# A change to a kernel

A Trainium2 kernel in Tile for eight cores. Each change is traced through the code before it is run; then its result is given, and at the end why.

## The inputs

From the reference program:

~~~python
D_MODEL = 1024
BATCH = 1
SEQ = 1024
DEPTH = 1
DEC_BATCH = 1
DEC_SEQ = 1024
PAST_LEN = 128
MIX_W = D_MODEL
POOL_W = MIX_W // 2
N_POOL = 4
POOL_GROUP = POOL_W // N_POOL
POOL_WINDOWS = (2, 4, 8, 16)
HEAD_DIM = 64
N_HEADS = (MIX_W - POOL_W) // HEAD_DIM
N_KV = 2
GROUP = N_HEADS // N_KV
Q_W = N_HEADS * HEAD_DIM
KV_W = N_KV * HEAD_DIM
IN_W = POOL_W + Q_W + 2 * KV_W
AX_DIM = HEAD_DIM // 2
ROPE_THETA = 10000.0
GRID_W = 64
Q_BLOCK = 128
D_FF = ((8 * D_MODEL // 3 + 255) // 256) * 256
PLE_DIM = 256
EPS = 1e-6
kernel_name = "hybrid_pool_gqa_axial_encoder"
_drawn_inputs = setup_float32
def setup_float32(seed: int = 0) -> dict:
    key = jax.random.key(0)
    ks = jax.random.split(key, 24)
    f32 = jnp.float32
    def nrm(k, shape, scale):
        return jax.random.normal(k, shape, f32) * scale
    def gain(k, shape):
        return 1.0 + 0.05 * jax.random.normal(k, shape, f32)
    return {
        "x_prompt": nrm(ks[0], (BATCH, SEQ, D_MODEL), 1.0),
        "x_sample": nrm(ks[1], (DEC_BATCH, DEC_SEQ, D_MODEL), 1.0),
        "p_prompt": nrm(ks[2], (DEPTH, BATCH, SEQ, PLE_DIM), 1.0),
        "p_sample": nrm(ks[3], (DEPTH, DEC_BATCH, DEC_SEQ, PLE_DIM), 1.0),
        "ln_mix_pre": gain(ks[4], (DEPTH, D_MODEL)),
        "ln_mix_post": gain(ks[5], (DEPTH, D_MODEL)),
        "w_in": nrm(ks[6], (DEPTH, D_MODEL, IN_W), D_MODEL ** -0.5),
        "pool_w": nrm(ks[7], (DEPTH, N_POOL, POOL_GROUP, POOL_GROUP), POOL_GROUP ** -0.5),
        "pool_scale": gain(ks[8], (DEPTH, POOL_W)),
        "q_norm": gain(ks[9], (DEPTH, HEAD_DIM)),
        "k_norm": gain(ks[10], (DEPTH, HEAD_DIM)),
        "w_out": nrm(ks[11], (DEPTH, MIX_W, D_MODEL), MIX_W ** -0.5),
        "ln_ffn_pre": gain(ks[12], (DEPTH, D_MODEL)),
        "ln_ffn_post": gain(ks[13], (DEPTH, D_MODEL)),
        "w_gate": nrm(ks[14], (DEPTH, D_MODEL, D_FF), D_MODEL ** -0.5),
        "w_up": nrm(ks[15], (DEPTH, D_MODEL, D_FF), D_MODEL ** -0.5),
        "w_down": nrm(ks[16], (DEPTH, D_FF, D_MODEL), D_FF ** -0.5),
        "w_ple_proj": nrm(ks[17], (DEPTH, PLE_DIM, D_MODEL), PLE_DIM ** -0.5),
        "w_ple_gate": nrm(ks[18], (DEPTH, D_MODEL, D_MODEL), D_MODEL ** -0.5),
        "b_ple_gate": nrm(ks[19], (DEPTH, D_MODEL), 0.02),
    }
def setup_float32(seed=0):
    import zlib
    import numpy as np
    out = dict(_drawn_inputs(seed))
    spreads = {}
    factors = {'q_norm': 8.0, 'k_norm': 8.0, 'b_ple_gate': 29.053}
    for name, (base, spread) in spreads.items():
        noise = np.random.default_rng([zlib.crc32(name.encode()), seed]).standard_normal(out[name].shape)
        drawn = base * np.exp(spread * noise) if base else spread * noise
        out[name] = __import__('jax').numpy.asarray(drawn.astype(out[name].dtype))
    for name, factor in factors.items():
        out[name] = (out[name] * factor).astype(out[name].dtype)
    return out
def setup_inputs():
    return {k: jnp.asarray(v).astype(jnp.bfloat16) for k, v in setup_float32(0).items()}
~~~

## The kernel

This version passes the check below. Parts that the changes do not touch are left out, as marked.

~~~python
import contextlib
import numpy as np
import concourse.bass as bass
import concourse.tile as tile
from concourse import mybir
from concourse.kernels.custom_comms.operand import DstId, remote_transfer
from concourse.libnrt import PhysicalAddress, get_dma_mask_from_physical, logical_to_physical_core_id
BF = mybir.dt.bfloat16
F16 = mybir.dt.float16
F32 = mybir.dt.float32
ALU = mybir.AluOpType
ACT = mybir.ActivationFunctionType
AX = mybir.AxisListType
_SHARD = ("core_a", "core_b", "hbm")
EPS = 1e-6
WINDOWS = (2, 4, 8, 16)
MSCALE = 256.0
# ... lines 18 to 22 left out
def _tables():
# ... lines 24 to 36 left out
    for g, w in enumerate(WINDOWS):
        lo = np.clip(t - w // 2, 0, 1023)
        hi = np.clip(t + (w - 1 - w // 2), 0, 1023)
        cnt[:, g, :] = (1.0 / (hi - lo + 1)).reshape(8, 128)
# ... lines 41 to 46 left out
def kernel(tc, ins, outs):
# ... lines 48 to 52 left out
    ones_d = nc.inline_tensor(np.full((1, 4096), MSCALE, np.float16), name="ones_tab")
    id16_d = nc.inline_tensor(np.eye(128, dtype=np.float16), name="ident_tab")
    xs = [ins["x_prompt"], ins["x_sample"]]
    ps = [ins["p_prompt"], ins["p_sample"]]
    w_in, w_out = ins["w_in"][0], ins["w_out"][0]
    w_gate, w_up, w_down = ins["w_gate"][0], ins["w_up"][0], ins["w_down"][0]
    w_pg, w_pp = ins["w_ple_gate"][0], ins["w_ple_proj"][0]
    ET = mybir.EngineType
    pid = nc.partition_id()
    with contextlib.ExitStack() as stack, (
        tc.sbuf_pool(name="wr", bufs=8)) as wr, (
        tc.sbuf_pool(name="cst", bufs=1)) as cst, (
        tc.sbuf_pool(name="act", bufs=1)) as act, (
        tc.sbuf_pool(name="tmp", bufs=2)) as tmp, (
# ... lines 67 to 69 left out
        p1 = ph1.enter_context(tc.sbuf_pool(name="p1", bufs=1))
        def pbank(shape, dt=F32, tag="st", bufs=3):
            return ps_pool.tile(shape, dt, name="ps_" + tag, tag=tag, bufs=bufs)
        def pbig(shape, dt=F32):
            return ps_pool.tile(shape, dt, name="ps_s", tag="s", bufs=2)
        warm = cst.tile([128, 512], BF, name="warm")
        nc.vector.memset(warm[:], 0.0)
        wps = pbig([128, 2, 512])
        for i in range(9):
            nc.tensor.matmul(wps[:, 0, :], lhsT=warm[:, 0:128], rhs=warm[:], start=True, stop=True)
        nc.scalar.preload_act_table(ACT.Exp)
        x_sb = act.tile([128, 2, 1024], BF, name="x_sb")
        for t in range(2):
            nc.sync.dma_start(out=x_sb[:, t, :], in_=xs[t][0, bass.ds(pid * 128, 128), :])
        id16 = cst.tile([128, 128], F16, name="id16")
        nc.scalar.dma_start(out=id16[:], in_=id16_d[:, :])
        g8 = cst.tile([8, 2, 128], BF, name="g8")
        nc.scalar.dma_start(out=g8[:, 0, :], in_=ins["ln_mix_pre"][0].rearrange("(a b) -> a b", a=8))
        qkn = cst.tile([128, 2, 64], BF, name="qkn")
        nc.scalar.dma_start(out=qkn[:, 0, :], in_=ins["k_norm"][0].partition_broadcast(128))
        rope = cst.tile([128, 128], F32, name="rope")
        nc.scalar.dma_start(out=rope[:], in_=rope_d[bass.ds(pid * 128, 128), :])
        nc.scalar.dma_start(out=qkn[:, 1, :], in_=ins["q_norm"][0].partition_broadcast(128))
        xh_sb = tmp.tile([128, 1024], BF, name="xh_sb", tag="h", bufs=2)[0:32, :]
        why = "pid is in range(8)"
        left = nc.s_assert_within((pid > 0) * (pid * 128 - 8), 0, 1016, skip_runtime_bounds_check_because=why)
        right = nc.s_assert_within((pid < 7) * (pid * 128 + 128), 0, 1016, skip_runtime_bounds_check_because=why)
        for t in range(2):
            nc.gpsimd.dma_start(out=xh_sb[t * 16:t * 16 + 8, :], in_=xs[t][0, bass.ds(left, 8), :])
            nc.gpsimd.dma_start(out=xh_sb[t * 16 + 8:t * 16 + 16, :], in_=xs[t][0, bass.ds(right, 8), :])
        hmask = cst.tile([32, 1], F32, name="hmask")
        nc.gpsimd.dma_start(out=hmask[:], in_=mask_d[bass.ds(pid * 32, 32), :])
        def wtile(src, ncols, pool=None, bufs=None):
            pool = pool or wr
            t_ = pool.tile([128, 4096], BF, name="wr", tag="wr")
            v = t_[:, 0:src.shape[1] * ncols].rearrange("p (a n) -> p a n", n=ncols)
            d = nc.sync.dma_start(out=v, in_=src)
# ... lines 107 to 144 stand in the diff
            return tmp.tile([128, 2], F32, name="ss", tag="ss", bufs=6)
        def square(src, acc, parts=128):
# ... lines 147 to 153 stand in the diff
            v = vtile()
            nc.vector.tensor_scalar(out=v[:, 0:1], in0=ss[:, 0:1], scalar1=1.0 / 1024, scalar2=eps, op0=ALU.mult, op1=ALU.add)
            nc.vector.scalar_tensor_tensor(out=v[:, 1:2], in0=ss[:, 1:2], scalar=1.0 / 1024, in1=v[:, 0:1], op0=ALU.mult, op1=ALU.add)
            return v[:, 1:2]
        hT = p1.tile([128, 8, 2, 144], F16, name="hT")
        gT = cst.tile([128, 2, 8], F32, name="gT")
        def gain_T(i):
            pg8 = pbank([128, 8], BF, tag="o", bufs=1)
            nc.tensor.transpose(pg8[:], g8[:, i, :], idb[0:8, 0:8])
            nc.vector.tensor_copy(gT[:, i, :], pg8[:])
        def x_T(t):
            pt = pbank([128, 8, 128], BF)
            for k in range(8):
                nc.tensor.transpose(pt[:, k, :], x_sb[:, t, k * 128:(k + 1) * 128], idb[:])
            for hf in range(2):
                ks = slice(hf * 4, hf * 4 + 4)
                nc.vector.tensor_tensor(out=hT[:, ks, t, 8:136], in0=pt[:, ks, :], in1=gT[:, 0, ks].unsqueeze(2).to_broadcast([128, 4, 128]), op=ALU.mult)
        gain_T(0)
        ssx = sstile()
        for t in range(2):
            x_T(t)
            square(x_sb[:, t, :], ssx[:, t:t + 1])
        epsx = cst.tile([128, 2], F32, name="epsx")
        vx = vtile()[:, 0:2]
        nc.vector.tensor_scalar(out=vx, in0=ssx[:], scalar1=1.0 / 1024, scalar2=EPS, op0=ALU.mult, op1=ALU.add)
        nc.vector.tensor_scalar(out=epsx[:], in0=vx, scalar1=EPS, scalar2=None, op0=ALU.mult)
        rx = power(vx, n=2)
        def table(i, sc):
            C = cst.tile([128, 64], F32, name=f"C{i}")
            S = cst.tile([128, 64], F32, name=f"S{i}")
            gn = qkn[:, i, :]
            nc.vector.scalar_tensor_tensor(out=C[:], in0=gn, scalar=sc, in1=rope[:, 0:64], op0=ALU.mult, op1=ALU.mult)
            gp = gn.rearrange("p (i two) -> p i two", two=2)
            Sv = S[:].rearrange("p (i two) -> p i two", two=2)
            rv = rope[:, 64:128].rearrange("p (i two) -> p i two", two=2)
            for a in range(2):
                nc.vector.scalar_tensor_tensor(out=Sv[:, :, a], in0=gp[:, :, 1 - a], scalar=sc, in1=rv[:, :, a], op0=ALU.mult, op1=ALU.mult)
            return C, S
        def rope_square(src, na, nb):
            n = na * nb
            sq = tmp.tile([128, 512], F32, name="sq", tag="t2k", bufs=4)
            nc.scalar.activation(sq[:, 0:n * 64].rearrange("p (a b d) -> p a b d", a=na, d=64), src, ACT.Square)
            return sq
        def rope_norm(src, sq, na, nb, tab, eps_ap, out, eng):
            C, S = tab
            n = na * nb
            sh = [128, na, nb, 64]
            hsh = [128, na, nb, 32]
            V = nc.vector
            def v4(t_):
                return t_[:, 0:n * 64].rearrange("p (a b d) -> p a b d", a=na, d=64)
            def h4(ap, a):
                return ap.rearrange("p a b (i two) -> p a b i two", two=2)[:, :, :, :, a]
            ss = tmp.tile([128, 16], F32, name="ssh", tag="ssh", bufs=3)
            t1 = tmp.tile([128, 512], F32, name="t1", tag="t2k", bufs=4)
            t2 = tmp.tile([128, 512], F32, name="t2", tag="t2k", bufs=4)
# ... lines 210 to 235 stand in the diff
                nc.tensor.matmul(pkv[:, t, :], lhsT=hT[:, k, t, 8:136], rhs=wkv[:, k, :], start=(k == 0), stop=(k == 7))
        kro = tmp.tile([128, 2, 2, 64], F16, name="kro", tag="kro", bufs=1)
# ... lines 238 to 245 stand in the diff
        qaug = p1.tile([65, 2, 2, 2, 2, 128], F16, name="qaug")
        pqs = [None, None]
        def q_proj(t, k0, k1):
            if k0 == 0:
                pqs[t] = pbig([128, 2, 512])
            for k in range(k0, k1):
                nc.tensor.matmul(pqs[t][:, 0, :], lhsT=hT[:, k, t, 8:136], rhs=wq[:, k, :], start=(k == 0), stop=(k == 7))
        def q_view(t):
            return pqs[t][:, 0, :].rearrange("p (a h d) -> p a h d", a=1, d=64)
        def q_norm(t, sq, eng):
            qro = tmp.tile([128, 4, 2, 64], F16, name="qro", tag="qro", bufs=2)
            rope_norm(q_view(t), sq, 1, 8, tab_q, epsx[:, t:t + 1], qro[:].rearrange("p j g d -> p g j d"), eng)
            return qro
        def q_transpose(t, qro):
            pqt = pbank([128, 4, 128], F16)
            for j in range(4):
                nc.tensor.transpose(pqt[:, j, :], qro[:, j, :, :].rearrange("p g d -> p (g d)"), id16[:])
# ... lines 263 to 289 stand in the diff
            phv = ph[:].rearrange("p k (t s e) -> p k t s e", t=2, s=2)
# ... lines 291 to 308 stand in the diff
            nc.tensor.matmul(prb[:, 256:288], lhsT=ones[0:32, :], rhs=dg[0:32, 2, 0:32], start=True, stop=True)
            nc.scalar.copy(rb[:, :, 8:136], prb[:, 0:256].rearrange("p (t e) -> p t e", t=2))
# ... lines 311 to 329 stand in the diff
        w_out_r = w_out.rearrange("(ko p) n -> p ko n", p=128)
        wo = [wtile(w_out_r[:, 4 * i:4 * i + 4, :], 1024)[0] for i in range(2)]
# ... lines 332 to 338 stand in the diff
        wu_r = w_up.rearrange("(ko p) n -> p ko n", p=128)
        wgt, wut = [], []
        def load_gu(i, pg=None, pu=None):
            n = min(512, 2816 - 512 * i)
            wgt.append(wtile(wg_r[:, :, 512 * i:512 * i + n], n, pg)[0])
# ... lines 344 to 391 stand in the diff
                nc.tensor.matmul(pe[:], lhsT=pT[:, t, k, :], rhs=wpp[:, k, hf * 512:(hf + 1) * 512], start=(k == 0), stop=(k == 1))
            nc.scalar.mul(e_sb[:, t, hf * 512:(hf + 1) * 512], pe[:], 0.5)
        pmaxs = [tmp.tile([128, 2, 2, 2], F32, name=f"pmax{n}", tag="pmax", bufs=4) for n in range(4)]
        def s_unit(n, j2, c):
            t, h = n // 2, n % 2
# ... lines 397 to 403 stand in the diff
            mx = tmp.tile([128, 4], F32, name="mx", tag="mx", bufs=2)
            nc.vector.tensor_tensor(out=mx[:].rearrange("p (g j) -> p g j", g=2), in0=pmaxs[n][:, 0], in1=pmaxs[n][:, 1], op=ALU.max)
            negms[n] = tmp.tile([128, 4], F16, name="negm", tag="negm", bufs=2)
            nc.vector.tensor_scalar(out=negms[n][:], in0=mx[:], scalar1=-1.0 / MSCALE, scalar2=None, op0=ALU.mult)
        def m_row(n):
            t, h = n // 2, n % 2
            pm = pbank([128, 512])
            for i in range(4):
                nc.tensor.matmul(pm[64:65, i * 128:(i + 1) * 128], lhsT=negms[n][:, i:i + 1], rhs=id16[:], start=True, stop=True)
            nc.scalar.copy(qaug[64:65, t, h].rearrange("p g j k -> p (g j k)"), pm[64:65, :])
        attns = [tmp.tile([128, 2, 4, 64], BF, name=f"attn{t}", tag="attn", bufs=2) for t in range(2)]
        LAG = 2
        def attn_steps(n):
            t, h = n // 2, n % 2
            po = pbank([128, 4, 65], tag="o", bufs=1)
            pend = []
            def pv(kb, PT):
                for i in range(4):
                    nc.tensor.matmul(po[:, i, :], lhsT=PT[:, i, :], rhs=vaug[:, kb, t, i // 2, :], start=(kb == 0 and i == 0), stop=(kb == 7 and i == 3), skip_group_check=True)
# ... lines 423 to 429 stand in the diff
                if len(pend) > LAG:
                    pv(*pend.pop(0))
                yield
            for a_ in pend:
                pv(*a_)
            rs = tmp.tile([128, 4], F32, name="rs", tag="rs", bufs=2)
            nc.vector.reciprocal(rs[:].unsqueeze(2), po[:, :, 64:65])
            nc.vector.tensor_tensor(out=attns[t][:, :, 2 * h:2 * h + 2, :], in0=po[:, :, 0:64].rearrange("p (g j) d -> p g j d", g=2),
                                    in1=rs[:].rearrange("p (g j) -> p g j", g=2).unsqueeze(3).to_broadcast([128, 2, 2, 64]), op=ALU.mult)
        def attn_T(n):
            t, h = n // 2, n % 2
            pa = pbank([128, 2, 128], BF)
            for g in range(2):
                nc.tensor.transpose(pa[:, g, :], attns[t][:, g, 2 * h:2 * h + 2, :].rearrange("p j d -> p (j d)"), idb[:])
            for g in range(2):
                nc.scalar.copy(mixT[:, 4 + 2 * g + h, t, :], pa[:, g, :])
        def chain():
# ... lines 447 to 457 stand in the diff
            n = i // 4
            if i % 4 == 3:
                neg_max(n)
            if i % 4 == 0 and n:
# ... lines 462 to 475 stand in the diff
        def post_norm(src, ss, gain, base, out, eps):
            r = power(mean_eps(ss, eps))
            n = tmp.tile([128, 1024], F32, name="n", tag="n", bufs=1)
            for hf in range(2):
                sl = slice(hf * 512, hf * 512 + 512)
                nc.vector.scalar_tensor_tensor(out=n[:, sl], in0=src[:, hf, :], scalar=r, in1=gain[:, sl], op0=ALU.mult, op1=ALU.mult)
            nc.gpsimd.tensor_tensor(out=out[:, 0:512], in0=n[:, 0:512], in1=base[:, 0:512], op=ALU.add)
            nc.vector.tensor_tensor(out=out[:, 512:1024], in0=n[:, 512:1024], in1=base[:, 512:1024], op=ALU.add)
        pmx, pss = [None, None], [None, None]
        def w_out_steps(t):
            pmx[t] = pbig([128, 2, 512])
            pss[t] = sstile()
            for hf in range(2):
                for i, k in enumerate(KO):
                    nc.tensor.matmul(pmx[t][:, hf, :], lhsT=mixT[:, k, t, :], rhs=wo[k // 4][:, k % 4, hf * 512:(hf + 1) * 512], start=(i == 0), stop=(i == 7))
                    if i == 7:
                        square(pmx[t][:, hf, :], pss[t][:, hf:hf + 1])
                    yield
        hs = [None, None]
# ... lines 495 to 513 stand in the diff
            i, o = b // 4, (b % 4) * 128
            n = nt * 128
            for a, w in enumerate((wgt, wut)):
                for k in range(8):
                    nc.tensor.matmul(pg[:, a, 0:n], lhsT=w[i][:, k, o:o + 128], rhs=h2T[:, k, t0:t0 + nt, :].rearrange("p t e -> p (t e)"), start=(k == 0), stop=(k == 7))
            th = tmp.tile([128, 256], F32, name="th", tag="th", bufs=3)
            nc.scalar.activation(th[:, 0:n], pg[:, 0, 0:n], ACT.Tanh, scale=0.5)
# ... lines 521 to 556 stand in the diff
        for i in range(3, 5):
            load_gu(i, wr2, wr2)
        load_gu(5, wr2, wr)
        wd_r = w_down.rearrange("(ko p) n -> p ko n", p=128)
        wd = []
        for i in range(6):
            n = min(4, 22 - 4 * i)
            wd.append(wtile(wd_r[:, 4 * i:4 * i + n, :], 1024)[0])
        gains["ln_ffn_post"] = p2.tile([128, 1024], BF, name="ln_ffn_post")
# ... lines 566 to 572 stand in the diff
            ffn(b, 0, 2)
        x2 = p2.tile([128, 2, 1024], F32, name="x2")
        x2T = p2.tile([128, 8, 2, 128], BF, name="x2T")
        gath = [wr2.tile([128, 4096], BF, name="wr", tag="wr").rearrange("p (r f) -> p r f", r=8) for i in range(4)]
        xbs = [None, None]
        def down(t):
            pd = pbig([128, 2, 512])
            ss = sstile()
            for hf in range(2):
                for k in range(22):
                    nc.tensor.matmul(pd[:, hf, :], lhsT=aT[:, k, t, :], rhs=wd[k // 4][:, k % 4, hf * 512:(hf + 1) * 512], start=(k == 0), stop=(k == 21))
                square(pd[:, hf, :], ss[:, hf:hf + 1])
            post_norm(pd, ss, gains["ln_ffn_post"], x1[:, t, :], x2[:, t, :], 4 * EPS)
            xbs[t] = tmp.tile([128, 1024], BF, name="xb", tag="h", bufs=2)
            for hf in (1, 0):
                nc.scalar.copy(xbs[t][:, hf * 512:hf * 512 + 512], x2[:, t, hf * 512:hf * 512 + 512])
        def x2_T(t):
            pt = pbank([128, 8, 128], BF)
            for k in (4, 5, 6, 7, 0, 1, 2, 3):
                nc.tensor.transpose(pt[:, k, :], xbs[t][:, k * 128:(k + 1) * 128], idb[:])
            for hf in (1, 0):
                nc.vector.tensor_copy(x2T[:, hf * 4:hf * 4 + 4, t, :], pt[:, hf * 4:hf * 4 + 4, :])
# ... lines 595 to 597 left out
        with tc.collective(replica_groups=[list(range(8))], shared_outs=[gt[:] for gt in gath], sems=4) as cc:
            for t in range(2):
                if t == 1:
                    x2_T(1)
                for hf in range(2):
                    sl = slice(hf * 512, (hf + 1) * 512)
                    pgt = pbank([128, 512])
# ... lines 605 to 607 left out
                    sg = tmp.tile([128, 512], F32, name="sgm", tag="t2k", bufs=4)
                    nc.scalar.activation(sg[:], pgt[:], ACT.Tanh, scale=0.5)
                    m = tmp.tile([128, 512], F32, name="eg", tag="t2k", bufs=4)
                    nc.vector.scalar_tensor_tensor(out=m[:], in0=sg[:], scalar=1.0, in1=e_sb[:, t, sl], op0=ALU.add, op1=ALU.mult)
                    y = tmp.tile([128, 512], BF, name="y", tag="y", bufs=4)
                    nc.vector.tensor_tensor(out=y[:], in0=m[:], in1=x2[:, t, sl], op=ALU.add)
                    i = t * 2 + hf
                    cc.remote_dma_broadcast_einops(gath[i][:], y[:], remote_sem=cc.sems[i], repeat="R p f -> S p R f")
            for i in range(4):
                cc.wait_inc(cc.sems[i], 16, acquire=[gath[i][:]])
        for i in range(4):
            t, hf = i // 2, i % 2
            nc.sync.dma_start(out=outs[t][0, :, hf * 512:(hf + 1) * 512].rearrange("(r p) f -> p r f", p=128), in_=gath[i][:])
        stack.close()
~~~

## The check

Each version is built for the chip and then run in the instruction-level simulator with its race detector on. The run must end, and the outputs must be finite and agree with the reference within bounds. A version can fail by a data race, a semaphore race, a deadlock, NaN or inf, wrong values, a read of memory that it has not written, or a refusal by the build. The simulator fills memory that was never written with NaN and refuses most reads of bytes that still belong to an earlier tile. Tile gives a tile its slot at its first write; tiles of one tag take their slots in the order in which the code first writes them, while other ready work may be reordered; a deadlock over slots is found when the kernel is built. The race detector takes semaphore waits and drains, with what follows from them, as order. Queue order serves between TensorE's matmuls and transposes, except in the row-tile case below; on another engine it does not order a compute instruction's write after an earlier compute instruction's read, whatever the distance. It also counts as data races, when nothing orders them, two engines on one PSUM bank and 32-partition quadrant, reads included; two matmuls from different row tiles of one tiling mode into one bank and quadrant; and two Pool instructions in which different Q7 cores both read or both write the same 16 partitions, the cores being counted from each operand's start partition. A wait on an engine's compute instruction covers its earlier compute instructions. Most reads of SBUF or PSUM bytes last written under another tensor's name are refused, padding included.

## Change 1, to the kernel above

~~~diff
--- before.py
+++ after.py
@@ -107,38 +107,29 @@
             return v, d
         w_in_r = w_in.rearrange("(ko p) n -> p ko n", p=128)
         wkv, _ = wtile(w_in_r[:, :, 1024:1280], 256)
-        kaug = p1.tile([65, 2, 2, 1024], F16, name="kaug")
-        nc.sync.dma_start(out=kaug[64:65].rearrange("o g t k -> o (g t k)"), in_=ones_d[:, :])
+        kaug = p1.tile([65, 8, 2, 2, 128], F16, name="kaug")
+        nc.sync.dma_start(out=kaug[64:65].rearrange("o r g t k -> o (r g t k)"), in_=ones_d[:, :])
         icnt = p1.tile([128, 4, 128], F16, name="icnt")
         nc.sync.dma_start(out=icnt[:].rearrange("p a b -> p (a b)"), in_=cnt_d[bass.ds(pid, 1), :].flatten().partition_broadcast(128))
-        wq, _ = wtile(w_in_r[:, :, 512:1024], 512)
-        wu, _ = wtile(w_in_r[:, :, 0:512], 512)
+        wq = wr.tile([128, 4096], BF, name="wr", tag="wr").rearrange("p (a n) -> p a n", n=512)
+        for hf in range(2):
+            nc.sync.dma_start(out=wq[:, 4 * hf:4 * hf + 4, :], in_=w_in_r[:, 4 * hf:4 * hf + 4, 512:1024])
+        nc.sync.dma_start(out=g8[:, 1, :], in_=ins["ln_ffn_pre"][0].rearrange("(a b) -> a b", a=8))
         p_sb = p1.tile([128, 2, 256], BF, name="p_sb")
         for t in range(2):
             nc.sync.dma_start(out=p_sb[:, t, :], in_=ps[t][0, 0])
-        wpp, _ = wtile(w_pp.rearrange("(ko p) n -> p ko n", p=128), 1024)
+        wu, _ = wtile(w_in_r[:, :, 0:512], 512)
         ones = cst.tile([128, 128], F16, name="ones")
         nc.vector.memset(ones[:], 1.0)
         onesb = cst.tile([1, 128], BF, name="onesb")
         nc.vector.memset(onesb[:], 1.0)
-        mhalf = cst.tile([128, 4], F32, name="mhalf")
+        mhalf = cst.tile([128, 8], F32, name="mhalf")
         nc.vector.memset(mhalf[:], -0.5)
         vaug = p1.tile([128, 8, 2, 2, 65], BF, name="vaug")
-        nc.vector.memset(vaug[:, :, :, :, 64:65], 1.0)
+        mine_v = p1.tile([128, 2, 2, 65], BF, name="mine_v")
+        nc.vector.memset(mine_v[:, :, :, 64:65], 1.0)
         idb = cst.tile([128, 128], BF, name="idb")
         nc.vector.tensor_copy(idb[:], id16[:])
-        I32 = mybir.dt.int32
-        def newton_steps(v, n):
-            a = tmp.tile([128, 16], F32, name="nwa", tag="nwa", bufs=2)[:, 0:n]
-            y = tmp.tile([128, 16], F32, name="nwy", tag="nwy", bufs=4)[:, 0:n]
-            V = nc.vector
-            st = [lambda: V.tensor_scalar(out=a.bitcast(I32), in0=v.bitcast(I32), scalar1=1, scalar2=None, op0=ALU.logical_shift_right),
-                  lambda: V.tensor_scalar(out=y.bitcast(I32), in0=a.bitcast(I32), scalar1=-1.0, scalar2=float(0x5f3759df), op0=ALU.mult, op1=ALU.add)]
-            for _ in range(2):
-                st += [lambda: V.tensor_tensor(out=a, in0=y, in1=y, op=ALU.mult),
-                       lambda: V.scalar_tensor_tensor(out=a, in0=a, scalar=-0.5, in1=v, op0=ALU.mult, op1=ALU.mult),
-                       lambda: V.scalar_tensor_tensor(out=y, in0=a, scalar=1.5, in1=y, op0=ALU.add, op1=ALU.mult)]
-            return y, st
         def vtile():
             return tmp.tile([128, 16], F32, name="var", tag="var", bufs=4)
         def sstile():
@@ -147,7 +138,7 @@
             junk = tmp.tile([128, 1024], BF, name="junk", tag="junk", bufs=1)[0:parts, 0:src.free_size()]
             nc.scalar.activation(junk, src, ACT.Square, accum_out=acc)
         def power(v, parts=128, n=1):
-            r = tmp.tile([128, 2], F32, name="rstd", tag="rstd", bufs=6)[0:parts, 0:n]
+            r = tmp.tile([128, 8], F32, name="rstd", tag="rstd", bufs=6)[0:parts, 0:n]
             nc.gpsimd.tensor_tensor(out=r, in0=v, in1=mhalf[0:parts, 0:n], op=ALU.pow)
             return r
         def mean_eps(ss, eps):
@@ -210,26 +201,20 @@
             def bc(ap, shape):
                 return ap.unsqueeze(1).unsqueeze(1).to_broadcast(shape)
             S2 = S[:].rearrange("p (i two) -> p i two", two=2)
-            V.tensor_tensor(out=v4(t1), in0=src, in1=bc(C[:], sh), op=ALU.mult)
             V.tensor_reduce(out=ss[:, 0:n], in_=sq[:, 0:n * 64].rearrange("p (h d) -> p h d", d=64), axis=AX.X, op=ALU.add)
             v = vtile()
-            y, st = newton_steps(v[:, 0:n], n)
-            V.tensor_tensor(out=h4(v4(t2), 0), in0=h4(src, 1), in1=bc(S2[:, :, 0], hsh), op=ALU.mult)
             V.scalar_tensor_tensor(out=v[:, 0:n].rearrange("p (a b) -> p a b", a=na), in0=ss[:, 0:n].rearrange("p (a b) -> p a b", a=na),
                                    scalar=1.0 / 64, in1=eps_ap.unsqueeze(2).to_broadcast([128, na, nb]), op0=ALU.mult, op1=ALU.add)
-            V.tensor_tensor(out=h4(v4(t2), 1), in0=h4(src, 0), in1=bc(S2[:, :, 1], hsh), op=ALU.mult)
-            st[0]()
-            if eng is V:
-                eng.tensor_tensor(out=t1[:, 0:n * 64], in0=t1[:, 0:n * 64], in1=t2[:, 0:n * 64], op=ALU.add)
-                for f in st[1:]:
-                    f()
-            else:
-                for f in st[1:]:
-                    f()
-                eng.tensor_tensor(out=t1[:, 0:n * 64], in0=t1[:, 0:n * 64], in1=t2[:, 0:n * 64], op=ALU.add)
+            y = power(v[:, 0:n], n=n)
+            V.tensor_tensor(out=v4(t1), in0=src, in1=bc(C[:], sh), op=ALU.mult)
+            for a in range(2):
+                V.tensor_tensor(out=h4(v4(t2), a), in0=h4(src, 1 - a), in1=bc(S2[:, :, a], hsh), op=ALU.mult)
+            eng.tensor_tensor(out=t1[:, 0:n * 64], in0=t1[:, 0:n * 64], in1=t2[:, 0:n * 64], op=ALU.add)
             eng.tensor_tensor(out=out, in0=v4(t1), in1=y.rearrange("p (a b) -> p a b", a=na).unsqueeze(3).to_broadcast(sh), op=ALU.mult)
-        mine = p1.tile([128, 512], F16, name="mine")
-        every = p1.tile([128, 8, 512], F16, name="every")
+        tab_k = table(0, 1.0)
+        mine_k = p1.tile([128, 2, 128], F16, name="mine_k")
+        mine_ka = p1.tile([64, 2, 2, 128], F16, name="mine_ka")
+        every = p1.tile([128, 8, 2, 128], F16, name="every")
         pkv = pbank([128, 2, 256], tag="o", bufs=1)
         for t in range(2):
             for k in range(8):
@@ -238,8 +223,7 @@
         pk_src = pkv[:, :, 0:128].rearrange("p t (g d) -> p t g d", g=2)
         ksq = rope_square(pk_src, 2, 2)
         for t in range(2):
-            nc.scalar.activation(mine[:, 256 + t * 128:384 + t * 128].bitcast(BF), pkv[:, t, 128:256], ACT.Copy, scale=rx[:, t:t + 1])
-        tab_k = table(0, 1.0)
+            nc.scalar.activation(mine_v[:, t, :, 0:64], pkv[:, t, 128:256].rearrange("p (g d) -> p g d", g=2), ACT.Copy, scale=rx[:, t:t + 1])
         rope_norm(pk_src, ksq, 2, 2, tab_k, epsx[:], kro[:], nc.vector)
         tab_q = table(1, 0.125)
         qT = p1.tile([128, 2, 4, 128], F16, name="qT")
@@ -263,27 +247,32 @@
             nc.scalar.copy(qT[:, t, :, :], pqt[:])
             for g in range(2):
                 nc.vector.tensor_copy(qaug[0:64, t, :, g, :, :], qT[g * 64:(g + 1) * 64, t, :, :].rearrange("p (h j) k -> p h j k", h=2))
+        for i in range(3):
+            nc.tensor.matmul(wps[:, 0, :], lhsT=warm[:, 0:128], rhs=warm[:], start=True, stop=True)
         q_proj(0, 0, 8)
+        ssh = sstile()[0:32, 0:1]
+        square(xh_sb, ssh, 32)
         qsq0 = rope_square(q_view(0), 1, 8)
-        q_proj(1, 0, 4)
         pk = pbank([128, 2, 128], F16)
         for t in range(2):
             nc.tensor.transpose(pk[:, t, :], kro[:, t, :, :].rearrange("p g d -> p (g d)"), id16[:])
-        nc.vector.tensor_copy(mine[:, 0:256].rearrange("p (t d) -> p t d", t=2), pk[:])
+        pka = pbank([128, 2, 2, 128], F16)
+        for g in range(2):
+            for t in range(2):
+                nc.tensor.transpose(pka[0:64, g, t, :], kro[:, t, g, :], id16[:])
+        nc.vector.tensor_copy(mine_k[:], pk[:])
+        nc.scalar.copy(mine_ka[:], pka[0:64])
+        vh = vtile()[0:32, 0:1]
+        nc.vector.tensor_scalar(out=vh, in0=ssh, scalar1=1.0 / 1024, scalar2=EPS, op0=ALU.mult, op1=ALU.add)
         ue = p1.tile([128, 4, 288], F32, name="ue")
         rb = p1.tile([128, 2, 144], F32, name="rb")
-        ssh = sstile()[0:32, 0:1]
-        square(xh_sb, ssh, 32)
-        vh = vtile()[0:32, 0:1]
-        nc.vector.tensor_scalar(out=vh, in0=ssh, scalar1=1.0 / 1024, scalar2=EPS, op0=ALU.mult, op1=ALU.add)
-        with tc.collective(replica_groups=[list(range(8))], shared_outs=[every[:]], sems=1) as cc:
-            (recv,) = cc.sems
-            inc = cc.remote_dma_broadcast_einops(every[:], mine[:], remote_sem=recv, repeat="R p f -> S p R f")
+        GB = [list(range(8))]
+        with tc.collective(replica_groups=GB, shared_outs=[every[:], kaug[0:64], vaug[:]], sems=3) as cc:
+            inc = cc.remote_dma_broadcast_einops(every[:].rearrange("p r t k -> p r (t k)"), mine_k[:].rearrange("p t k -> p (t k)"), remote_sem=cc.sems[0], repeat="R p f -> S p R f")
+            inc = cc.remote_dma_broadcast_einops(kaug[0:64].rearrange("p r g t k -> p r (g t k)"), mine_ka[:].rearrange("p g t k -> p (g t k)"), remote_sem=cc.sems[1], repeat="R p f -> S p R f")
+            inc = cc.remote_dma_broadcast_einops(vaug[:].rearrange("p r t g d -> p r (t g d)"), mine_v[:].rearrange("p t g d -> p (t g d)"), remote_sem=cc.sems[2], repeat="R p f -> S p R f")
             trigger = cc.last_trigger
             rh = power(vh, 32)
-            q_proj(1, 4, 8)
-            qsq1 = rope_square(q_view(1), 1, 8)
-            q0 = q_norm(0, qsq0, nc.vector)
             ph = pbank([128, 8, 32], BF)
             for k in range(8):
                 nc.tensor.transpose(ph[:, k, :], xh_sb[:, k * 128:(k + 1) * 128], idb[0:32, 0:32])
@@ -291,18 +280,32 @@
             for t in range(2):
                 for s in range(2):
                     nc.vector.tensor_tensor(out=hT[:, :, t, s * 136:s * 136 + 8], in0=phv[:, :, t, s, :], in1=gT[:, 0, :].unsqueeze(2).to_broadcast([128, 8, 8]), op=ALU.mult)
+            q_proj(1, 0, 8)
+            q0 = q_norm(0, qsq0, nc.vector)
+            qsq1 = rope_square(q_view(1), 1, 8)
             rhm = tmp.tile([32, 1], F32, name="rhm", tag="rhm", bufs=1)
             nc.vector.tensor_tensor(out=rhm[:], in0=rh, in1=hmask[:], op=ALU.mult)
             dg = p1.tile([128, 3, 128], F16, name="dg")
             for t in range(2):
                 nc.vector.tensor_scalar(out=dg[:, t, :], in0=id16[:], scalar1=rx[:, t:t + 1], scalar2=None, op0=ALU.mult)
             nc.vector.tensor_scalar(out=dg[0:32, 2, 0:32], in0=id16[0:32, 0:32], scalar1=rhm[:], scalar2=None, op0=ALU.mult)
+            pT = p1.tile([128, 2, 2, 128], BF, name="pT")
+            ppt = pbank([128, 2, 2, 128], BF)
+            for t in range(2):
+                for k in range(2):
+                    nc.tensor.transpose(ppt[:, t, k, :], p_sb[:, t, k * 128:(k + 1) * 128], idb[:])
+            nc.scalar.copy(pT[:], ppt[:])
             def u_proj(g):
                 pu = pbank([128, 288])
                 for k in range(8):
                     nc.tensor.matmul(pu[:], lhsT=wu[:, k, g * 128:(g + 1) * 128], rhs=hT[:, k, :, :].rearrange("p t e -> p (t e)"), start=(k == 0), stop=(k == 7))
                 nc.scalar.copy(ue[:, g, :], pu[:])
+            def u_scale(g):
+                nc.gpsimd.tensor_tensor(out=ue[:, g, :], in0=ue[:, g, :], in1=rb[:].rearrange("p t e -> p (t e)"), op=ALU.mult)
             u_proj(0)
+            gain_T(1)
+            u_proj(1)
+            q_transpose(0, q0)
             prb = pbank([128, 288], tag="o", bufs=1)
             for t in range(2):
                 nc.tensor.matmul(prb[:, t * 128:(t + 1) * 128], lhsT=ones[:], rhs=dg[:, t, :], start=True, stop=True)
@@ -311,19 +314,15 @@
             prh = prb[:, 256:288].rearrange("p (t s e) -> p t s e", t=2, s=2)
             for s in range(2):
                 nc.scalar.copy(rb[:, :, s * 136:s * 136 + 8], prh[:, :, s, :])
-            q_transpose(0, q0)
-            u_proj(1)
             q1 = q_norm(1, qsq1, nc.gpsimd)
-            for g in range(2):
-                nc.gpsimd.tensor_tensor(out=ue[:, g, :], in0=ue[:, g, :], in1=rb[:].rearrange("p t e -> p (t e)"), op=ALU.mult)
-            u_proj(2)
-            q_transpose(1, q1)
-            u_proj(3)
-            for g in range(2, 4):
-                nc.gpsimd.tensor_tensor(out=ue[:, g, :], in0=ue[:, g, :], in1=rb[:].rearrange("p t e -> p (t e)"), op=ALU.mult)
-            cc.wait_inc(recv, inc, acquire=[every[:]])
+            u_scale(0)
+            u_scale(1)
+            cc.wait_inc(cc.sems[0], inc, acquire=[every[:]])
+            cc.wait_inc(cc.sems[1], inc, acquire=[kaug[0:64]])
+            cc.wait_inc(cc.sems[2], inc, acquire=[vaug[:]])
         poolw = p1.tile([128, 4, 128], BF, name="poolw")
-        first = nc.sync.dma_start(out=poolw[:], in_=ins["pool_w"][0].rearrange("g c d -> c g d"))
+        wpp, first = wtile(w_pp.rearrange("(ko p) n -> p ko n", p=128), 1024)
+        nc.sync.dma_start(out=poolw[:], in_=ins["pool_w"][0].rearrange("g c d -> c g d"))
         tc.add_manual_dep(first.ins, trigger.ins.name, mybir.DependencyInfo(mybir.DependencyClass.Sync, mybir.DependencyReason.DATA), reason="the exchange goes first")
         pscale = p1.tile([128, 512], BF, name="pscale")
         nc.sync.dma_start(out=pscale[:], in_=ins["pool_scale"][0].partition_broadcast(128))
@@ -332,7 +331,6 @@
         gains = {}
         gains["ln_mix_post"] = cst.tile([128, 1024], BF, name="ln_mix_post")
         nc.sync.dma_start(out=gains["ln_mix_post"][:], in_=ins["ln_mix_post"][0].partition_broadcast(128))
-        nc.sync.dma_start(out=g8[:, 1, :], in_=ins["ln_ffn_pre"][0].rearrange("(a b) -> a b", a=8))
         bple = cst.tile([1, 1024], BF, name="bple")
         nc.sync.dma_start(out=bple[:], in_=ins["b_ple_gate"][0:1, :])
         wg_r = w_gate.rearrange("(ko p) n -> p ko n", p=128)
@@ -344,48 +342,34 @@
             wut.append(wtile(wu_r[:, :, 512 * i:512 * i + n], n, pu)[0])
         for i in range(3):
             load_gu(i)
-        def kaug_fill(t, eng):
-            for g in range(2):
-                eng(kaug[0:64, g, t, :].rearrange("p (r k) -> p r k", r=8), every[g * 64:(g + 1) * 64, :, t * 128:(t + 1) * 128])
-        def vaug_fill(t, eng):
-            eng(vaug[:, :, t, :, 0:64], every[:, :, 256 + t * 128:256 + (t + 1) * 128].bitcast(BF).rearrange("p r (g d) -> p r g d", g=2))
         mixT = act.tile([128, 8, 2, 128], BF, name="mixT")
         mT = p1.tile([128, 4, 2, 128], BF, name="mT")
-        uev = ue[:].rearrange("p g (t e) -> p g t e", t=2)
-        prev = uev
-        for g in range(4):
-            w = WINDOWS[g]
-            sh = max(1, w // 4)
-            lo, hi = w // 2, 144 - (w // 2 - 1)
-            a = p1.tile([128, 4, 2, 144], F32, name="a", tag="a", bufs=2)
-            src = prev if g == 0 else prev[:, 1:5 - g]
-            if g == 0:
-                i0, i1 = src[:, :, :, lo - 1:hi - 1], src[:, :, :, lo:hi]
-            else:
-                i0, i1 = src[:, :, :, lo - sh:hi - sh], src[:, :, :, lo + sh:hi + sh]
-            for t in range(2):
-                nc.gpsimd.tensor_tensor(out=a[:, 0:4 - g, t, lo:hi], in0=i0[:, :, t], in1=i1[:, :, t], op=ALU.add)
-            md = tmp.tile([128, 2, 128], F32, name="md", tag="md", bufs=2)
-            nc.gpsimd.tensor_tensor(out=md[:], in0=a[:, 0, :, 8:136], in1=icnt[:, g:g + 1, :].to_broadcast([128, 2, 128]), op=ALU.mult)
-            nc.gpsimd.tensor_tensor(out=mT[:, g, :, :], in0=md[:], in1=uev[:, g, :, 8:136], op=ALU.subtract)
-            prev = a
-            if g == 1:
-                kaug_fill(1, nc.gpsimd.tensor_copy)
-                vaug_fill(1, nc.gpsimd.tensor_copy)
+        def mixer():
+            uev = ue[:].rearrange("p g (t e) -> p g t e", t=2)
+            prev = uev
+            for g in range(4):
+                w = WINDOWS[g]
+                sh = max(1, w // 4)
+                lo, hi = w // 2, 144 - (w // 2 - 1)
+                a = p1.tile([128, 4, 2, 144], F32, name="a", tag="a", bufs=2)
+                src = prev if g == 0 else prev[:, 1:5 - g]
+                if g == 0:
+                    i0, i1 = src[:, :, :, lo - 1:hi - 1], src[:, :, :, lo:hi]
+                else:
+                    i0, i1 = src[:, :, :, lo - sh:hi - sh], src[:, :, :, lo + sh:hi + sh]
+                for t in range(2):
+                    nc.gpsimd.tensor_tensor(out=a[:, 0:4 - g, t, lo:hi], in0=i0[:, :, t], in1=i1[:, :, t], op=ALU.add)
+                md = tmp.tile([128, 2, 128], F32, name="md", tag="md", bufs=2)
+                nc.gpsimd.tensor_tensor(out=md[:], in0=a[:, 0, :, 8:136], in1=icnt[:, g:g + 1, :].to_broadcast([128, 2, 128]), op=ALU.mult)
+                nc.gpsimd.tensor_tensor(out=mT[:, g, :, :], in0=md[:], in1=uev[:, g, :, 8:136], op=ALU.subtract)
+                prev = a
+            nc.gpsimd.tensor_tensor(out=poolw[:], in0=poolw[:], in1=pscale[:].rearrange("p (g d) -> p g d", g=4), op=ALU.mult)
         poolws = poolw
-        nc.gpsimd.tensor_tensor(out=poolws[:], in0=poolw[:], in1=pscale[:].rearrange("p (g d) -> p g d", g=4), op=ALU.mult)
         def pool_out(g):
             py = pbank([128, 2, 128])
             nc.tensor.matmul(py[:], lhsT=poolws[:, g, :], rhs=mT[:, g, :, :], start=True, stop=True)
             nc.scalar.copy(mixT[:, g, :, :], py[:])
-        pT = p1.tile([128, 2, 2, 128], BF, name="pT")
         e_sb = act.tile([128, 2, 1024], BF, name="e_sb")
-        def p_transpose():
-            ppt = pbank([128, 2, 2, 128], BF)
-            for t in range(2):
-                for k in range(2):
-                    nc.tensor.transpose(ppt[:, t, k, :], p_sb[:, t, k * 128:(k + 1) * 128], idb[:])
-            nc.scalar.copy(pT[:], ppt[:])
         def e_proj(t, hf):
             pe = pbank([128, 512])
             for k in range(2):
@@ -397,7 +381,7 @@
             sp = pbig([128, 2, 512])
             for g in range(2):
                 nc.tensor.matmul(sp[:, g, :], lhsT=qT[g * 64:(g + 1) * 64, t, 2 * h + j2, :],
-                                 rhs=every[g * 64:(g + 1) * 64, 4 * c:4 * c + 4, t * 128:(t + 1) * 128], start=True, stop=True)
+                                 rhs=every[g * 64:(g + 1) * 64, 4 * c:4 * c + 4, t, :], start=True, stop=True)
             nc.vector.tensor_reduce(out=pmaxs[n][:, c, :, j2], in_=sp[:], axis=AX.X, op=ALU.max)
         negms = [None] * 4
         def neg_max(n):
@@ -423,7 +407,7 @@
             for kb in range(8):
                 st = pbank([128, 2, 256])
                 for g in range(2):
-                    nc.tensor.matmul(st[:, g, :], lhsT=kaug[0:65, g, t, kb * 128:(kb + 1) * 128], rhs=qaug[0:65, t, h, g].rearrange("p j k -> p (j k)"), start=True, stop=True)
+                    nc.tensor.matmul(st[:, g, :], lhsT=kaug[0:65, kb, g, t, :], rhs=qaug[0:65, t, h, g].rearrange("p j k -> p (j k)"), start=True, stop=True)
                 PT = p1.tile([128, 4, 128], BF, name="PT", tag="PT", bufs=6)
                 nc.scalar.activation(PT[:].rearrange("p j k -> p (j k)"), st[:].rearrange("p g k -> p (g k)"), ACT.Exp)
                 pend.append((kb, PT))
@@ -447,11 +431,9 @@
             for n in range(4):
                 yield from attn_steps(n)
         units = [(n, j2, c) for n in range(4) for j2 in range(2) for c in range(2)]
-        kaug_fill(0, nc.scalar.copy)
-        vaug_fill(0, nc.scalar.copy)
-        fill = {0: p_transpose}
+        fill = {0: lambda: u_proj(2), 1: lambda: u_proj(3), 2: lambda: q_transpose(1, q1)}
         for i in range(4):
-            fill[i + 1] = lambda i=i: e_proj(i // 2, i % 2)
+            fill[i + 3] = lambda i=i: e_proj(i // 2, i % 2)
         at = chain()
         for i, u in enumerate(units):
             s_unit(*u)
@@ -462,14 +444,17 @@
                 m_row(n - 1)
             if i in fill:
                 fill[i]()
+            if i == 1:
+                u_scale(2)
+                u_scale(3)
+                mixer()
             if i >= 6:
                 next(at)
                 next(at)
-            if i in (11, 15):
-                attn_T(i // 4 - 2)
-            if i >= 10 and i < 14:
-                pool_out(i - 10)
-        gain_T_done = False
+            if i == 14:
+                attn_T(0)
+            if i == 15:
+                attn_T(1)
         x1 = act.tile([128, 2, 1024], F32, name="x1")
         h2T = act.tile([128, 8, 2, 128], F16, name="h2T")
         KO = (0, 1, 2, 3, 4, 6, 5, 7)
@@ -495,19 +480,22 @@
         def mid_norm(t):
             post_norm(pmx[t], pss[t], gains["ln_mix_post"], x_sb[:, t, :], x1[:, t, :], EPS)
             ss = sstile()
+            yield
             for hf in (1, 0):
                 square(x1[:, t, hf * 512:hf * 512 + 512], ss[:, hf:hf + 1])
             r = power(mean_eps(ss, EPS))
             hs[t] = tmp.tile([128, 1024], F16, name="h", tag="h", bufs=2)
+            yield
             nc.vector.tensor_scalar(out=hs[t][:, 0:512], in0=x1[:, t, 0:512], scalar1=r, scalar2=None, op0=ALU.mult)
-            nc.scalar.activation(hs[t][:, 512:1024], x1[:, t, 512:1024], ACT.Copy, scale=r)
+            nc.vector.tensor_scalar(out=hs[t][:, 512:1024], in0=x1[:, t, 512:1024], scalar1=r, scalar2=None, op0=ALU.mult)
+            yield
         def h2_T(t):
             pt = pbank([128, 8, 128], F16)
             for k in range(8):
                 nc.tensor.transpose(pt[:, k, :], hs[t][:, k * 128:(k + 1) * 128], id16[:])
-            for hf in range(2):
-                ks = slice(hf * 4, hf * 4 + 4)
-                nc.vector.tensor_tensor(out=h2T[:, ks, t, :], in0=pt[:, ks, :], in1=gT[:, 1, ks].unsqueeze(2).to_broadcast([128, 4, 128]), op=ALU.mult)
+            nc.vector.tensor_tensor(out=h2T[:, 0:4, t, :], in0=pt[:, 0:4, :], in1=gT[:, 1, 0:4].unsqueeze(2).to_broadcast([128, 4, 128]), op=ALU.mult)
+            for k in range(4, 8):
+                nc.scalar.activation(h2T[:, k, t, :], pt[:, k, :], ACT.Copy, scale=gT[:, 1, k:k + 1])
         aT = act.tile([128, 22, 2, 128], BF, name="aT")
         def ffn(b, t0, nt):
             pg = pbank([128, 2, 256])
@@ -521,36 +509,44 @@
             sg = tmp.tile([128, 256], F32, name="sg", tag="sg", bufs=3)
             nc.vector.scalar_tensor_tensor(out=sg[:, 0:n], in0=th[:, 0:n], scalar=1.0, in1=pg[:, 0, 0:n], op0=ALU.add, op1=ALU.mult)
             nc.vector.tensor_tensor(out=aT[:, b, t0:t0 + nt, :].rearrange("p t e -> p (t e)"), in0=pg[:, 1, 0:n], in1=sg[:, 0:n], op=ALU.mult)
-        w0 = w_out_steps(0)
-        wdone = False
-        i = 0
-        while True:
+        def steps(it, n):
+            for _ in range(n):
+                next(it, None)
+        w0, w1 = w_out_steps(0), w_out_steps(1)
+        m0, m1 = mid_norm(0), mid_norm(1)
+        for g in range(4):
+            pool_out(g)
+            next(at)
+            if g == 0:
+                m_row(3)
+            steps(w0, 2)
+        for i in range(4):
             if i == 1:
-                m_row(3)
-            tiles_left = next(at, "end") != "end"
-            for _ in range(2):
-                if not wdone and next(w0, "end") == "end":
-                    wdone = True
-                    mid_norm(0)
-            i += 1
-            if i == 5:
                 attn_T(2)
-            if not tiles_left:
-                break
+            next(at)
+            steps(w0, 2)
+        next(m0)
+        for i in range(4):
+            next(at)
+            if i > 1:
+                steps(w1, 1)
+        for _ in at:
+            pass
+        next(m0)
+        steps(w1, 4)
+        next(m0)
         attn_T(3)
-        gain_T(1)
-        for _ in w_out_steps(1):
-            pass
+        steps(w1, 6)
         h2_T(0)
-        early = 12
-        b0 = 0
-        for b in range(2):
-            ffn(b0, 0, 1)
-            b0 += 1
-        mid_norm(1)
-        while b0 < early:
-            ffn(b0, 0, 1)
-            b0 += 1
+        steps(w1, 4)
+        early = 8
+        for b in range(early):
+            ffn(b, 0, 1)
+            if b in (0, 2, 4):
+                next(m1)
+            if b == 6:
+                h2_T(1)
+        b0 = early
         ph1.close()
         p2 = stack.enter_context(tc.sbuf_pool(name="p2", bufs=1, reuse_waits="tile"))
         wr2 = stack.enter_context(tc.sbuf_pool(name="wr2", bufs=5, reuse_waits="tile"))
@@ -566,7 +562,6 @@
         nc.sync.dma_start(out=gains["ln_ffn_post"][:], in_=ins["ln_ffn_post"][0].partition_broadcast(128))
         wpg_r = w_pg.rearrange("(ko p) n -> p ko n", p=128)
         wpg = [wtile(wpg_r[:, 4 * i:4 * i + 4, :], 1024)[0] for i in range(2)]
-        h2_T(1)
         for b in range(b0):
             ffn(b, 1, 1)
         for b in range(b0, 22):
~~~

### Trace

1. Hunks in order.
 - 107: `kaug` becomes [65,8,2,2,128]; `wq` is loaded in two DMAs; `g8[:, 1]` loads early; `wpp` moves later; `mhalf` grows to 8 columns; `mine_v` is added; `newton_steps` is removed.
 - 147: `rstd` tile becomes [128,8].
 - 210: `rope_norm` takes `power`; `mine_k`, `mine_ka` and a smaller `every` appear.
 - 238: V goes into `mine_v`.
 - 263: three more matmuls on `wps`; new PSUM tile `pka`; three broadcasts on three semaphores.
 - 291 and 311: `u_proj`, `u_scale`, `gain_T(1)`, `pT` and the waits are rearranged.
 - 332 and 344: fills are removed; the pool mixer becomes `mixer()`.
 - 397 and 423: new indexing of `every` and `kaug`.
 - 447 and 462: the `fill` schedule; `pool_out` leaves the unit loop.
 - 495 to 566: `mid_norm` becomes a generator; the w_out, attention and ffn steps are interleaved anew.

2. `kaug`. Row 64 takes 8·2·2·128 = 4096 values, the width of `ones_d`. Rows 0:64 arrive from `mine_ka`, 512 elements per rank, which equals g·t·k = 2·2·128. `lhsT=kaug[0:65, kb, g, t, :]` reads 65 rows by 128 columns, and `kb` is the source rank. Every byte has a writer.

3. `vaug`. Its memset is removed; who writes column 64? `nc.vector.memset(mine_v[:, :, :, 64:65], 1.0)` fills it in the source, and the broadcast copies all 2·2·65 = 260 elements per rank. Columns 0:64 come from the activation for t = 0 and 1. Closed.

4. `every[..., t, :]` is [128,8,2,128], and `mine_k` holds `pk` as [t,k]. The score rhs `every[g*64:(g+1)*64, 4*c:4*c+4, t, :]` is 512 columns, one bank. It fits.

5. `power(v[:, 0:n], n=n)` has n = 4 for K and 8 for Q; `mhalf` and `r` have 8 columns. The operands are SBUF on GpSimd, all starting at partition 0. The input `v` is written by VectorE just above, and Tile adds the wait. In the q1 call the Pool instructions read only `t1`, `t2` and `y`; the PSUM `src` is read by VectorE alone.

6. `wps` is written again before `q_proj(0)`. Tag "s" has two slots: `wps` in one, `pqs[0]` in the other, and `pqs[1]` waits for the release of `wps`, whose last matmul precedes `pqs[0]` in code. There is no cycle, and the writers are all TensorE with full rows.

7. `pka` is 2·2·128 fp16 = 1024 bytes in one "st" bank. Its four transposes write even, unit-step runs. The reader `nc.scalar.copy(mine_ka[:], pka[0:64])` touches only the written half. Tag "o" now runs pg8, pkv, pg8, prb, po; the reads of each precede the next in code.

8. Weight slots. The order of tag "wr" stays wkv, wq, wu, wpp, wo, wo, then gate and up tiles. The ninth to twelfth take the slots of wkv, wq, wu and wpp. The last users are `u_proj(3)` at unit 1 and `e_proj` at unit 6; neither needs a load queued behind them. No cycle shows. Space shrinks in `every` by 4096 bytes, while the new `mine_*` tiles total 2056 against the old 1024.

9. The unit loop. Keys of `fill` are 0, 1, 2 and 3 to 6, without collision. At i = 1 `fill[1]` runs `u_proj(3)` before `u_scale(2)`, `u_scale(3)` and `mixer()`, so `ue` is complete for the mixer. `q_transpose(1, q1)` at i = 2 precedes the first t = 1 unit, i = 8.

10. The attention generator. There are 32 yields: units 6 to 15 make 20 calls. Call 9 (i = 10) finishes n = 0, and call 17 (i = 14) finishes n = 1. `attn_T(0)` at i = 14 and `attn_T(1)` at i = 15 therefore have their inputs. The next loops make calls 21 to 24, 25 to 28 and 29 to 32. Call 25 finishes n = 2 before `attn_T(2)` at i = 1. `m_row(3)` follows call 21, before n = 3 starts at call 25.

11. The w_out generator. `KO = (0, 1, 2, 3, 4, 6, 5, 7)`, one matmul per yield, and `steps(w0, 2)` advances two. Who writes `mixT[:, k, 0, :]` before each read? `attn_T(0)` wrote 4 and 6, `attn_T(1)` wrote 5 and 7. Rows 0 to 3 come only from `nc.scalar.copy(mixT[:, g, :, :], py[:])` in `pool_out(g)`. The old call `pool_out(i - 10)` in the unit loop is deleted, so the only calls are in the new loop. By hand:
 - g = 0: `pool_out(0)` writes index 0; then w0 reads k = 0 and k = 1.
 - g = 1: `pool_out(1)` writes index 1; then w0 reads k = 2 and k = 3.
 - g = 2: `pool_out(2)` writes index 2; then w0 reads k = 4 and 6.
 - g = 3: `pool_out(3)` writes index 3; then w0 reads k = 5 and 7.

 At the second step of g = 0 the read of `mixT[:, 1, 0, :]` has no earlier writer in the code.

12. Could scheduling save it? Dependencies follow the traced order: the matmul with k = 1 is an earlier reader, and the copy in `pool_out(1)` becomes a write after a read, which waits for it. The later copy is thus held behind the matmul, and no data race arises. `mixT` is an `act` tile under its own name with one buffer, so no earlier printed tile filled these bytes. The same holds for k = 2 and k = 3 at g = 1. Three lhsT operands of `pmx[0][:, 0, :]` are unwritten on every core; the hf = 1 pass at steps 9 to 16 reads them after they are written.

13. The remainder. w1 advances 2 + 4 + 6 + 4 = 16, and `attn_T(2)` and `attn_T(3)` come before its indices 4, 6 and 5, 7. `mid_norm` has three yields, met by three `next(m0)` calls before `h2_T(0)` and by `next(m1)` at b = 0, 2, 4 before `h2_T(1)` at b = 6. `scale=gT[:, 1, k:k + 1]` was written by `gain_T(1)`. These close.

14. Weighing. The exchange, slots and renamed tiles show no fault, and no cycle was found that would stop the build earlier. The certain fault is the w_out step running ahead of `pool_out`: `mixT` indices 1, 2 and 3 for t = 0 are read before they are written. The NaN fill would spread from there into `pmx[0]` and the first output, but the unwritten read comes first. The forecast is a failure by a read of never-written memory.

Verdict before the run: it reads memory that it has not written, or goes out of bounds (chance of passing: 3 in 100).

### Result

The version read memory that it had not written, or went out of bounds.

~~~text
concourse.bass_interp.WorkerFailure: Worker process crashed during simulation: 1 (exit code 1), 2 (exit code 1), 3 (exit code 1), 4 (exit code 1), 5 (exit code 1), 6 (exit code 1), 7 (exit code 1), 8 (exit code 1)
Worker 1 raised RuntimeError: Attempt to read data for sbuf tensor mixT_440 (id: 86) accessed memory that's uninitialized
(The other workers' errors are in this exception's `raised`, and on stderr.)
~~~

## Trying a fix

Step 11 found this fault: `mixT_440` in all eight workers is its `mixT`, whose indices 1, 2 and 3 for t = 0 lack writers. All four pool outputs must precede `steps(w0, 2)`; reordering `KO` would also disturb w1, which needs 5 and 7 last.

~~~diff
--- before.py
+++ after.py
@@ -517,4 +517,5 @@
         for g in range(4):
             pool_out(g)
+        for g in range(4):
             next(at)
             if g == 0:
~~~

All four copies into `mixT[:, 0:4]` now precede the first w0 matmul in code, for both t, so Tile makes the matmuls wait. Generator counts stay at 32 attention calls and 16 steps per w_out. The four `py` tiles pass through three "st" slots, each freed by its own copy, so no cycle is expected. The remaining risk is a fault in the exchange or the later interleaving that the early stop hid. Chance of passing: 86 in 100.

The patched version passed the check.

The run confirms that this order ends the fault under this check; the patched version was not run on a chip. It is a cure that gives up spreading `pool_out` between attention and w_out steps. "All four pool outputs must precede `steps(w0, 2)`" is too strong: the first trip needs indices 0 and 1, the second 2 and 3. "In all eight workers" overreads: the message prints the tile for worker 1 alone.

## Why change 1 failed

The rule that decides the case is that Tile orders a read only after writes traced before it; a write traced later becomes a write after a read and waits for the reader. In the kernel before the change, `pool_out(i - 10)` at i = 10 to 13 was traced before every w_out step. A chip would be harmed: the matmuls would take whatever bytes lay there into `pmx[0][:, 0, :]` and so into the first output (not run).

The trace in hindsight. The forecast was right and by the real cause. Step 11 decided it, and step 12 showed that scheduling cannot save it.

Step 5 is false in a detail: "In the q1 call the Pool instructions read only `t1`, `t2` and `y`" leaves out the `pow` in `power`, which also runs on GpSimd and reads `v` and `mhalf`. Both are SBUF tiles, so no Pool instruction there touches PSUM and the step's conclusion stands. Step 4 misstates a shape: `every` is [128,8,2,128], while `every[..., t, :]` is [128,8,128]; its count of 512 columns is right.

The message settles the tile but not the index. The patched version, which adds one line, passed, so no other fault in the change fails this check, which step 8 had left at "No cycle shows". Step 13 counted m1's yields and w1's 16 steps correctly. No step needed a left-out line for the finding.

To carry over. When a producer loop and a stepped generator that consumes its results are merged into one loop, check per trip that each piece the generator reads has been written earlier in the code, piece by piece and not by number alone, since Tile orders a read only after writes traced before it.
